# A change to a kernel

A Trainium2 kernel in raw Bass. Each change is traced through the code before it is run; then its result is given, and at the end why.

## The inputs

From the reference program:

~~~python
D_MODEL = 1024
BATCH = 1
SEQ = 512
DEPTH = 2
HEAD_DIM = 64
GM_GROUPS = 4
GM_CHUNK = 128
GM_WIDTH = GM_GROUPS * HEAD_DIM
DA_HEADS = 4
DA_QK_DIM = HEAD_DIM // 2
DA_V_DIM = HEAD_DIM
DA_QK_WIDTH = DA_HEADS * 2 * DA_QK_DIM
DA_WIDTH = DA_HEADS * DA_V_DIM
NSA_HEADS = 8
NSA_KV_GROUPS = 2
NSA_WIDTH = NSA_HEADS * HEAD_DIM
NSA_KV_WIDTH = NSA_KV_GROUPS * HEAD_DIM
CMP_LEN = 32
CMP_STRIDE = 16
CMP_HIDDEN = 256
SLC_LEN = 64
SLC_TOPK = 16
WIN = 512
FORCE_BONUS = 1000.0
Q_BLOCK = 128
SLC_Q_BLOCK = 64
D_FF = 2816
ROPE_THETA = 10000.0
EPS = 1e-6
N_MOD = 9
D_MIX = GM_WIDTH + DA_WIDTH + NSA_WIDTH
IN_WIDTHS = (GM_WIDTH, GM_WIDTH,
             DA_QK_WIDTH, DA_QK_WIDTH, DA_WIDTH,
             NSA_WIDTH, NSA_KV_WIDTH, NSA_KV_WIDTH, NSA_KV_WIDTH,
             NSA_KV_WIDTH, NSA_KV_WIDTH, NSA_KV_WIDTH, 3 * NSA_HEADS)
D_IN = 2 * GM_WIDTH + 2 * DA_QK_WIDTH + DA_WIDTH + NSA_WIDTH + 6 * NSA_KV_WIDTH + 3 * NSA_HEADS
DEPTH_2 = 1
D_MIX_2 = D_MODEL
def setup_inputs(seed=0):
    out = dict(first_inputs(seed))
    for name, value in second_inputs(seed + 1).items():
        if name != "x":
            out[name + "_2"] = value
    return out
def setup_inputs(seed=0):
    import zlib
    import numpy as np
    out = dict(_drawn_inputs(seed))
    spreads = {}
    factors = {'gm_ln_g': 5.217, 'da_lambda': 8.0, 'da_sub_g': 4.984, 'nsa_cmp_pe': 28.253}
    for name, (base, spread) in spreads.items():
        noise = np.random.default_rng([zlib.crc32(name.encode()), seed]).standard_normal(out[name].shape)
        drawn = base * np.exp(spread * noise) if base else spread * noise
        out[name] = __import__('jax').numpy.asarray(drawn.astype(out[name].dtype))
    for name, factor in factors.items():
        out[name] = (out[name] * factor).astype(out[name].dtype)
    return out
~~~

## The kernel

This version passes the check below. Parts that the changes do not touch are left out, as marked.

~~~python
import math
from contextlib import ExitStack
import numpy as np
import concourse.bass as bass
from concourse import mybir
F32 = mybir.dt.float32
U32 = mybir.dt.uint32
F32R = mybir.dt.float32r
BF16 = mybir.dt.bfloat16
ALU = mybir.AluOpType
ACT = mybir.ActivationFunctionType
X = mybir.AxisListType.X
P = 128
D = 1024
S = 512
L = 2
KD = D // P
TT = S // P
# ... lines 19 to 25 left out
ALPHA = 2 ** 0.25
# ... lines 27 to 30 left out
C_IDENT, C_ONES, C_BLK, C_MASK, C_ROTD, C_ROTN = 0, 128, 256, 384, 512, 640
# ... lines 32 to 45 left out
    def add(self, ins):
        ins.then_inc(self.sem, 1)
        self.n += 1
# ... lines 49 to 58 left out
def semaphores(nc, ctx, names, stage):
    sems = {}
# ... lines 61 to 63 left out
        sems[n] = own if many else own[0]
# ... lines 65 to 69 left out
class Handover:
    def __init__(self):
        self.before, self.now = None, None
    def take(self, nc, stage, names):
        ctx = ExitStack()
        self.now = (ctx, semaphores(nc, ctx, names, stage))
        return self.now[1]
# ... lines 77 to 82 left out
        self.before = self.now
# ... lines 84 to 99 left out
        M = T.sems.take(nc, "first", "lc_c lc_silu lc_const lc_x*2 lc_par m_row*8 m_dot m_ch m_pre n_sq n_sum n_root n_rstd "
                                "w_in*4 w_hi w_lo")
# ... lines 102 to 177 left out
S_SEMS = "w_in*2 w_hi w_lo w_mm "
Q_SEMS = "n_sq n_acc n_sum n_root n_rstd "
class Stream:
    def __init__(self, nc, T, M, first):
        self.nc, self.T, self.M, self.first = nc, T, M, first
# ... lines 183 to 191 left out
            pe.sem_inc(self.M["w_mm"], 4)
# ... lines 193 to 197 left out
    def round(self, act, i, j):
        act.wait_ge(self.M["w_in"][j % 2], i * 32 + 16 * (j // 2) + 16)
        act.wait_ge(self.M["w_mm"], i * 4 + j + 1)
        self.nc.scalar.activation(self.T.whi[:, j % 4], self.T.wraw[:, j % 2], ACT.Copy).then_inc(self.M["w_hi"], 1)
# ... lines 202 to 229 left out
def keep_busy(nc, T, pe, out, n, width=S):
    for _ in range(n):
        nc.tensor.matmul(out[:, 0:width], T.const[:, C_IDENT:C_IDENT + P], T.const[:, 0:width], start=True, stop=True,
                         skip_group_check=True)
class Sums:
    def __init__(self, nc, T, M, acc, sq, ps):
        self.nc, self.T, self.M, self.acc, self.sq, self.ps = nc, T, M, acc, sq, ps
# ... lines 237 to 242 left out
    def add(self, pool, o):
        pool.wait_ge(self.M["n_sq"], o + 1)
        if o >= 2:
            pool.wait_ge(self.M["n_acc"], o - 1)
        self.nc.gpsimd.tensor_tensor(self.acc, self.acc, self.sq[:, o % 2], ALU.add).then_inc(self.M["n_acc"], 1)
# ... lines 248 to 253 left out
    def root(self, act):
        act.wait_ge(self.M["n_sum"], 1)
        self.nc.scalar.activation(self.T.root[:, :], self.ps[:, 0:TT], ACT.Sqrt, bias=self.T.eps[:, 0:1]).then_inc(self.M["n_root"], 1)
    def rstd(self, dve):
        dve.wait_ge(self.M["n_root"], 1)
        widen(self.nc, self.T, dve, self.M["n_rstd"])
    def spread(self, pe):
        spread(self.nc, self.T, pe, self.M["n_rstd"], self.T.psN)
def token_sums(nc, T, out, x, first, last):
    for t in range(TT):
        mm = nc.tensor.matmul(out[:, t:t + 1], x[:, t * P:(t + 1) * P], T.const[:, C_ONES:C_ONES + 1],
                              start=first and t == 0, stop=last and t == TT - 1, skip_group_check=True)
    return mm
def widen(nc, T, dve, sem):
    nc.vector.reciprocal(T.inv[:, :], T.root[:, :]).then_inc(sem, 1)
    dve.wait_ge(sem, 1)
    wide = T.wide[:, :].rearrange("p (t m) -> p t m", t=TT)
    for a in range(2):
        nc.vector.tensor_copy(wide[:, 2 * a:2 * a + 2], T.inv[:, 2 * a:2 * a + 2].unsqueeze(2).to_broadcast([P, 2, P])
                              ).then_inc(sem, 1)
def spread(nc, T, pe, sem, out):
    for t in range(TT):
        pe.wait_ge(sem, t // 2 + 2)
        mm = nc.tensor.matmul(out[:, t * P:(t + 1) * P], T.wide[:, t * P:(t + 1) * P], T.const[:, C_IDENT:C_IDENT + P],
                              start=True, stop=True, skip_group_check=True)
    return mm
N_SEMS = "n_u n_hi n_lo "
def norm_split(nc, T, M, u, hi, lo, gain, shift, act=None, dve=None):
# ... lines 282 to 300 left out
        nc.vector.tensor_tensor(lo[:, k], x[:, k], hi[:, k].bitcast(F32), ALU.subtract).then_inc(M["x_lo"], 1)
# ... lines 302 to 305 left out
def ffn(nc, T, layer, which):
# ... lines 307 to 311 left out
    EARLY = 0 if which else 7
# ... lines 313 to 317 left out
    with ExitStack() as ctx:
        M = T.sems.take(nc, f"ffn{which}", FFN_SEMS)
        sb = lambda n, s, t=F32: ctx.enter_context(nc.sbuf_tensor(n + T.tag + str(which), s, t))
# ... lines 321 to 329 left out
        c3.enter_context(nc.sbuf_tensor("f_hold" + T.tag + str(which), [P, 2 * (KF - KL), S], F32R))
        sg = sb("f_sg", [P, 2, S])
# ... lines 332 to 340 left out
        psD = ctx.enter_context(nc.psum_tensor("f_psD" + T.tag + str(which), [P, 2, S], F32))
        W = Stream(nc, T, M, layer * LAYER_T + (FFN_T + PROJ_T + OUT_T if which else 0))
# ... lines 343 to 510 left out
def proj_mix(nc, T, layer):
    with ExitStack() as ctx:
        M = T.sems.take(nc, "proj_mix", N_SEMS + S_SEMS + "n_h p_rope p_wt p_tmm p_tout z_act z_dve "
                                "r_w r_rot r_t1 r_rope r_ch r_var r_root r_tri r_vn r_gelu r_sq r_sg r_y r_sig "
                                "c_w1 c_pe c_zero c_mm1 c_silu c_turn c_hid c_mm2 c_k c_rot")
        sb = lambda n, s, t=F32: ctx.enter_context(nc.sbuf_tensor(n + T.tag, s, t))
# ... lines 517 to 520 left out
        st = sb("r_st", [P, 3, 16])
# ... lines 522 to 532 left out
        W = Stream(nc, T, M, layer * LAYER_T + FFN_T)
        psZ = ctx.enter_context(nc.psum_tensor("p_psZ" + T.tag, [P, 2, S], F32))
        psT = ctx.enter_context(nc.psum_tensor("p_psT" + T.tag, [P, 2, S], F32))
# ... lines 536 to 549 left out
        with nc.Block() as block:
# ... lines 551 to 727 left out
            def _(dve):
# ... lines 729 to 748 left out
                for t in range(TT):
                    for c, (c0, cn) in enumerate(chunks):
                        dve.wait_ge(M["p_tmm"], 2 * t + c + 1)
                        nc.vector.tensor_copy(T.tok[:, t, c0:c0 + cn], psT[:, c, 0:cn]).then_inc(M["p_tout"], 1)
# ... lines 753 to 773 left out
                nc.vector.tensor_scalar(st[:, 1], st[:, 1], 1.0 / HD, EPS, ALU.mult, ALU.add).then_inc(M["r_var"], 1)
# ... lines 775 to 819 left out
        T.sems.leave()
def soft_attention(nc, T):
# ... lines 822 to 826 left out
    SLOTS, LAG = 4, 3
# ... lines 828 to 840 left out
    with ExitStack() as ctx:
        M = T.sems.take(nc, "soft_attention", "a_s a_nm a_e a_rc a_pr a_ch a_t a_te a_td a_pv a_o "
                                "a_cs a_cm a_ce a_cp a_ct a_cte a_gate b_sq b_sum b_mean b_root b_wide b_mm b_y")
        sb = lambda n, s: ctx.enter_context(nc.sbuf_tensor(n + T.tag, s, F32))
# ... lines 845 to 854 left out
        root = sb("a_root", [P, 16])
        rstd = sb("a_rstd", [P, 16])
# ... lines 857 to 860 left out
        psS = ctx.enter_context(nc.psum_tensor("a_psS" + T.tag, [P, 2, 2, S], F32))
        psT = ctx.enter_context(nc.psum_tensor("a_psT" + T.tag, [P, 2, S], F32))
        psO = ctx.enter_context(nc.psum_tensor("a_psO" + T.tag, [P, S], F32))
# ... lines 864 to 867 left out
        with nc.Block() as block:
            @block.sync
            def _(sp):
                T.sems.zero_before(sp)
# ... lines 872 to 980 left out
            def _(act):
                def exps(g):
# ... lines 983 to 986 left out
                    for h in range(2):
# ... lines 988 to 990 left out
                        nc.scalar.activation(pb[:, g % SLOTS, h, 0:n], psS[:, g % 2, h, 0:n], ACT.Exp,
                                             bias=nm[:, g % SLOTS, h:h + 1], scale=1.0,
                                             accum_out=total).then_inc(M["a_e"], 1)
                def take_turned(g):
# ... lines 995 to 999 left out
                    nc.scalar.activation(PT[:, v % 2, s, 0, 0:i + 1, :].rearrange("p k q -> p (k q)"),
                                         psT[:, n % 2, 0:(i + 1) * P], ACT.Copy).then_inc(M["a_te"], 1)
                for g in range(G + LAG):
# ... lines 1003 to 1011 left out
                    if u == 5 and 1 - DA_TILES <= t <= 0:
                        n = t + DA_TILES - 1
                        act.wait_ge(M["a_o"], n + 1)
                        nc.scalar.activation(sq[:, n], oT[:, n], ACT.Square).then_inc(M["b_sq"], 1)
                    if t == 1 and u == 0:
                        act.wait_ge(M["b_mean"], 1)
                        nc.scalar.activation(root[:, :], root[:, :], ACT.Sqrt, bias=T.eps[:, 0:1]).then_inc(M["b_root"], 1)
# ... lines 1019 to 1033 left out
            def _(dve):
# ... lines 1035 to 1048 left out
                def weights(g):
# ... lines 1050 to 1060 left out
                    else:
                        nc.vector.reciprocal(rc[:, q], sm[:, q]).then_inc(M["a_rc"], 1)
                def take_turned(g):
# ... lines 1064 to 1068 left out
                    nc.vector.tensor_copy(PT[:, v % 2, s, 1, 0:i + 1, :].rearrange("p k q -> p (k q)"),
                                          psT[:, n % 2, 0:(i + 1) * P]).then_inc(M["a_td"], 1)
                def cmp_maxima(t):
# ... lines 1072 to 1082 left out
                    nc.vector.tensor_tensor(csv, csv, top, ALU.subtract).then_inc(M["a_cm"], 1)
# ... lines 1084 to 1095 left out
                def out(t):
                    dve.wait_ge(M["a_pv"], TT * (t + 1))
                    to = oT[:, t] if t < DA_TILES else T.y[:, 4 + t - DA_TILES]
                    nc.vector.tensor_copy(to, psO[:, :]).then_inc(M["a_o"], 1)
                def da_mean():
# ... lines 1101 to 1103 left out
                    nc.vector.tensor_tensor(root[:, :], root[:, :], inv[:, :], ALU.mult).then_inc(M["b_mean"], 1)
# ... lines 1105 to 1138 left out
        T.sems.leave()
def out_proj(nc, T, at):
    with ExitStack() as ctx:
        M = T.sems.take(nc, "out_proj", S_SEMS + Q_SEMS + "x_hi x_lo o_res o_pre")
        yh = ctx.enter_context(nc.sbuf_tensor("o_yh" + T.tag, [P, KD, S], F32R))
        yl = ctx.enter_context(nc.sbuf_tensor("o_yl" + T.tag, [P, KD, S], F32R))
        acc = ctx.enter_context(nc.sbuf_tensor("o_acc" + T.tag, [P, S], F32))
        sq = ctx.enter_context(nc.sbuf_tensor("o_sq" + T.tag, [P, 2, S], F32))
        pre = ctx.enter_context(nc.sbuf_tensor("o_pre" + T.tag, [P, 16], F32))
        W = Stream(nc, T, M, at)
        ps = ctx.enter_context(nc.psum_tensor("o_ps" + T.tag, [P, 4, S], F32))
        Q = Sums(nc, T, M, acc[:, :], sq, T.psN)
        with nc.Block() as block:
            @block.sync
            def _(sp):
                T.sems.zero_before(sp)
# ... lines 1155 to 1160 left out
            def _(act):
                W.ahead(act=act)
                for k in range(KD):
                    nc.scalar.activation(yh[:, k], T.y[:, k], ACT.Copy).then_inc(M["x_hi"], 1)
                W.round(act, 0, 3)
                nc.scalar.activation(pre[:, 0:1], T.eps[:, 0:1], ACT.Sqrt).then_inc(M["o_pre"], 1)
# ... lines 1167 to 1183 left out
            def _(pe):
# ... lines 1185 to 1187 left out
                for n in range(2, OUT_T):
                    if n >= 4:
                        pe.wait_ge(M["o_res"], n - 3)
# ... lines 1191 to 1195 left out
            def _(dve):
                split(nc, M, T.y, yh, yl, dve)
                for o in range(KD):
                    dve.wait_ge(M["w_mm"], o + 5)
                    xt = T.xT[:, o]
                    nc.vector.scalar_tensor_tensor(xt, ps[:, o % 4], T.mod[:, o + 40:o + 41], xt, ALU.mult,
                                                   ALU.add).then_inc(M["o_res"], 1)
                Q.rstd(dve)
        T.sems.leave()
Z_TILES = ("G0", "G1", "A0", "A1", "Q0", "K0", "PI0", "PI1", "Q1", "K1", "CH0", "CH1", "GC0", "GC1", "GB0", "GB1")
BY_DVE = ("A0", "A1", "GC0", "GC1", "GB0", "GB1")
MIX_T = 16 + KD
def second_mix(nc, T):
    NZ2 = len(Z_TILES)
# ... lines 1210 to 1217 left out
    for s in range(NZ2):
# ... lines 1219 to 1224 left out
    widths = [P * (i + 1) for i in range(TT)]
    starts = [sum(widths[:i]) for i in range(TT)]
    with ExitStack() as ctx:
# ... lines 1228 to 1234 stand in the diff
        y = sb("m_y", [P, KD, S])
        wt = sb("m_wt", [P, KD, 256])
        tok = sb("m_tok", [P, TT, 256])
        qk = sb("m_qk", [P, 4, S])
        sg = sb("m_sg", [P, 2, S])
        chs = sb("m_chs", [P, 2, S])
        stay = sb("k_stay", [P, 2, sum(widths)])
        take = sb("k_take", [P, 2, sum(widths)])
# ... lines 1243 to 1249 left out
        diag = sb("v_diagb", [P, 2, W31 - TAPS, P])
# ... lines 1251 to 1253 left out
        psZ = ctx.enter_context(nc.psum_tensor("m_psZ", [P, 2, S], F32))
        psS = ctx.enter_context(nc.psum_tensor("k_psS", [P, 2, S], F32))
        psT = ctx.enter_context(nc.psum_tensor("k_psT", [P, 2, S], F32))
        psO = ctx.enter_context(nc.psum_tensor("k_psO", [P, S], F32))
# ... lines 1258 to 1263 stand in the diff
        ident = T.const[:, C_IDENT:C_IDENT + P]
        ones = T.const[:, C_ONES:C_ONES + P]
        c256 = T.const[:, C_BLK256:C_BLK256 + P]
        outs = [psZ[:, 0], psZ[:, 1], psS[:, 0], psS[:, 1]]
# ... lines 1268 to 1275 left out
        with nc.Block() as block:
            @block.sync
            def _(sp):
                T.sems.zero_before(sp)
# ... lines 1280 to 1289 left out
            def _(pe):
# ... lines 1291 to 1342 left out
                for s in range(NZ2 + 1):
# ... lines 1344 to 1368 left out
                    if s == 14:
                        pe.wait_ge(M["v_conv"], 2 * TAPS + 2)
                        pe.wait_ge(M["v_dc"], 4)
                        for a in range(2):
                            mm = nc.tensor.matmul(psD[:, :], c256, h[:, a], start=a == 0, stop=a == 1)
                        mm.then_inc(M["v_mu"], 1)
                    if s == NZ2:
                        pe.wait_ge(M["v_sq"], 2)
                        for a in range(2):
                            mm = nc.tensor.matmul(psD[:, :], c256, sg[:, a], start=a == 0, stop=a == 1)
# ... lines 1379 to 1382 left out
                W.pair(pe, psZ, xh, xl, M["x_lo"], NZ2, KD, ORDER)
                pe.wait_ge(M["k_sig"], 2 * U)
                for o in range(2, KD):
                    if o >= 4:
# ... lines 1387 to 1401 stand in the diff
                def taken_from(name, out, func=ACT.Copy):
                    if name[0] == "V":
                        act.wait_ge(M["v_tmm"], int(name[1]) + 1)
                        src = bank(name)[:, 0:256]
                    else:
                        act.wait_ge(M["w_mm"], Z_TILES.index(name) + 5)
                        src = bank(name)
                    nc.scalar.activation(out, src, func).then_inc(M["z_act"], 1)
                def odds(un):
# ... lines 1411 to 1414 left out
                    for out, sign in ((stay, -scale), (take, scale)):
                        nc.scalar.activation(out[:, hd % 2, cols], psS[:, un % 2, 0:widths[i]], ACT.Sigmoid,
                                             scale=sign).then_inc(M["k_sig"], 1)
                def take_turned(un):
# ... lines 1419 to 1422 left out
                    nc.scalar.activation(PT[:, 0:i + 1, i * P:(i + 1) * P],
                                         psT[:, un % 2, 0:(i + 1) * P].rearrange("p (k q) -> p k q", q=P),
                                         ACT.Copy).then_inc(M["k_te"], 1)
                def diags(lo, hi):
                    for n in range(lo, hi):
                        a, tap = divmod(n, W31 - TAPS)
                        w = q1[:, Q_CAW + 31 * a + TAPS + tap:Q_CAW + 31 * a + TAPS + tap + 1]
                        nc.scalar.activation(diag[:, a, tap], ident, ACT.Copy, scale=w).then_inc(M["v_diag"], 1)
                def high(k):
                    nc.scalar.activation(xh[:, k], y[:, k], ACT.Copy).then_inc(M["x_hi"], 1)
                for k in range(KD):
                    act.wait_ge(M["x_f"], k + 1)
                    nc.scalar.activation(xh[:, k], T.xT[:, k], ACT.Copy).then_inc(M["x_hi"], 1)
                W.round(act, 0, 3)
                diags(0, 2 * (W31 - TAPS))
                for s in range(2, NZ2 + 1):
# ... lines 1439 to 1456 left out
                    if s in (6, 8):
                        a = (s - 6) // 2
                        act.wait_ge(M["v_dmm"], a + 1)
                        nc.scalar.activation(sg[:, a], psD[:, :], ACT.Copy).then_inc(M["v_dc"], 1)
# ... lines 1461 to 1465 left out
                    if s == 15:
                        for a in range(2):
                            act.wait_ge(M["v_cen"], a + 1)
                            nc.scalar.activation(sg[:, a], h[:, a], ACT.Square).then_inc(M["v_sq"], 1)
                act.wait_ge(M["w_mm"], NZ2 + 4)
# ... lines 1471 to 1479 left out
                nc.scalar.activation(T.rstd[:, :], psD[:, :], ACT.Sqrt, bias=T.eps[:, 1:2]).then_inc(M["v_root"], 1)
                act.wait_ge(M["k_o"], 2)
                high(7)
                for a in range(2):
                    act.wait_ge(M["v_nrm"], a + 1)
                    nc.scalar.activation(h[:, a], h[:, a], ACT.Silu, scale=q1[:, Q_NG + a:Q_NG + a + 1],
# ... lines 1486 to 1500 stand in the diff
                for buf, pad in ((u, PADA), (pin, PADP), (sumA, PADP), (sumB, PADP)):
                    nc.gpsimd.memset(buf[:, :, 0:pad], 0.0).then_inc(M["v_pad"], 1)
                def add(out, src, a, by):
                    nc.gpsimd.tensor_tensor(out[:, a, PADP:], src[:, a, PADP:], src[:, a, PADP - by:PADP + S - by],
                                            ALU.add).then_inc(M["v_win"], 1)
                W.rest(pool, 0, 3)
                W.rest(pool, 1, 0)
                for s in range(2, NZ2 + 1):
# ... lines 1509 to 1521 left out
                for o in range(KD):
# ... lines 1523 to 1525 left out
                    if 1 <= o < KD - 1:
                        pool.wait_ge(M["o_res"], o + 1)
                        if o >= 2:
                            pool.wait_ge(M["n_acc"], o - 1)
                        nc.gpsimd.tensor_tensor(acc, acc if o >= 2 else T.xT[:, 0], T.xT[:, o],
                                                ALU.add).then_inc(M["n_acc"], 1)
            @block.vector
            def _(dve):
                link = Chain(dve, M["v_ch"])
                def low(k, n):
                    dve.wait_ge(M["x_hi"], KD + n + 1)
                    nc.vector.tensor_tensor(xl[:, k], y[:, k], xh[:, k].bitcast(F32), ALU.subtract).then_inc(M["x_lo"], 1)
                def product(name, out, other):
                    dve.wait_ge(M["w_mm"], Z_TILES.index(name) + 5)
# ... lines 1540 to 1550 left out
                def out(t):
                    dve.wait_ge(M["k_pv"], H * t + H)
                    nc.vector.tensor_copy(y[:, 6 + t], psO[:, :]).then_inc(M["k_o"], 1)
                for k in range(KD + 1):
                    if k < KD:
                        nc.vector.scalar_tensor_tensor(T.xT[:, k], T.xT[:, k], q1[:, Q_FG + k:Q_FG + k + 1],
                                                       T.psN[:, :], ALU.mult, ALU.mult).then_inc(M["x_f"], 1)
                    if k:
                        dve.wait_ge(M["x_hi"], k)
                        nc.vector.tensor_tensor(xl[:, k - 1], T.xT[:, k - 1], xh[:, k - 1].bitcast(F32),
                                                ALU.subtract).then_inc(M["x_lo"], 1)
# ... lines 1562 to 1566 left out
                for s in range(3, NZ2 + 1):
# ... lines 1568 to 1571 left out
                    if s == 13:
                        for a in range(2):
                            dve.wait_ge(M["v_dc"], a + 1)
                            dve.wait_ge(M["v_conv"], 2 * TAPS - 1 + a)
                            nc.vector.tensor_tensor(h[:, a], h[:, a], sg[:, a], ALU.add).then_inc(M["v_conv"], 1)
# ... lines 1577 to 1603 left out
                    if s == 11:
# ... lines 1605 to 1614 left out
                        for n, rows, a in parts:
                            nc.vector.tensor_tensor(pooled[rows, a, 0:16], first[rows, a], pin[rows, a, PADP:PADP + 16],
                                                    ALU.subtract).then_inc(M["v_pool"], 1)
# ... lines 1618 to 1631 left out
                    if s == 15:
                        dve.wait_ge(M["v_mu"], 1)
                        for a in range(2):
                            nc.vector.tensor_tensor(h[:, a], h[:, a], psD[:, :], ALU.subtract).then_inc(M["v_cen"], 1)
                for n, k in enumerate(ORDER[:4]):
                    low(k, n)
                dve.wait_ge(M["v_root"], 1)
                nc.vector.reciprocal(T.rstd[:, :], T.rstd[:, :]).then_inc(M["v_rcp"], 1)
                out(1)
                dve.wait_ge(M["v_rcp"], 1)
                for a in range(2):
                    nc.vector.tensor_tensor(h[:, a], h[:, a], T.rstd[:, :], ALU.mult).then_inc(M["v_nrm"], 1)
# ... lines 1644 to 1658 stand in the diff
    link.add(nc.vector.tensor_tensor(B["cand"].rearrange("p (a b) -> p a b", b=TOP),
                                     T.topv[:, 2 * n].unsqueeze(2).to_broadcast(full),
                                     T.topv[:, 2 * n + 1].unsqueeze(1).to_broadcast(full), ALU.add))
# ... lines 1662 to 1667 left out
    nc.vector.tensor_scalar(B["dif"], B["best"], B["best"][:, 0:1], None, ALU.subtract).then_inc(M["h_dif"], 1)
# ... lines 1669 to 1682 left out
    link(nc.vector.scalar_tensor_tensor(B["key"][:, 0], B["key"][:, 0], float(KEYS), B["key"][:, 1],
# ... lines 1684 to 1687 left out
    link(nc.vector.reciprocal(B["sum"], B["sum"]))
    link(nc.vector.tensor_scalar(T.gates[:, n], B["dif"], B["sum"], None, ALU.mult))
    dve.sem_inc(M["h_pick"], 1)
SLOTS_OWN = 4
def peer(nc, T):
# ... lines 1693 to 1695 left out
    LOW, TOPS, SPARE, OWN = 5, 4, 2, SLOTS_OWN
    EARLY = OWN + SPARE
    SLOT0 = 5
    TOTAL = GROUPS * TOP
    sets = ([(j, PAIR) for j in range(0, FIRST, PAIR)] + [(j, FOUR) for j in range(FIRST, TOTAL - TOP, FOUR)]
            + [(j, 1) for j in range(TOTAL - TOP, TOTAL)])
    ASETS = FIRST // PAIR
# ... lines 1703 to 1709 stand in the diff
        xh, xl, keys, q, scores_kept = T.xh, T.xl, T.keys, T.q, T.kept
        dot, wgt, diag, aid = T.dot, T.wgt, T.diag, T.aid
        rest, st, mv = T.rest, T.st, T.mv
        tmp = q
        lnp = keys[:, :, :].rearrange("p n k -> p (n k)").rearrange("p (a d) -> p a d", a=2)
        r = q[:, :, :].rearrange("p n t -> p (n t)")
        spare = T.xT[:, :, :].rearrange("p (s k) t -> p s (k t)", k=4)
        early = [T.own[:, i] for i in range(OWN)] + [spare[:, i] for i in range(SPARE)]
        late = [T.low[:, i] for i in range(LOW)] + [T.top[:, i] for i in range(TOPS)] + early
        slots = late
        slot_of = [LOW + TOPS + j % EARLY if j < FIRST else (j - FIRST) % len(late) for j in range(TOTAL)]
        turn_of = [slot_of[:j].count(s) for j, s in enumerate(slot_of)]
        user = {}
        earlier = []
# ... lines 1724 to 1733 stand in the diff
        with nc.Block() as block:
            @block.sync
            def _(sp):
                T.sems.zero_before(sp)
                W.ahead(sp=sp)
                for n in range(4, NQ2):
                    W.load(sp, n // 4, n % 4)
                    if n == 5:
                        sp.dma_start(keys[:, :, :], T.d["keys"]).then_inc(M["e_keys"], 16)
                sp.wait_ge(M["e_sc"], NQ2)
# ... lines 1744 to 1748 left out
                    sp.wait_ge(M["g_fin"], TT + c)
                    sp.dma_start(T.d["out"][TT - 1, :, c * S:(c + 1) * S], r[:, c * S:(c + 1) * S]).then_inc(M["g_out"], 16)
                sp.wait_ge(M["g_out"], 16 * (TT + 1))
# ... lines 1752 to 1757 stand in the diff
                        pool.wait_ge(M["g_mm"], earlier[j] + 1)
                    elif j < FIRST:
                        if slot_of[j] >= LOW + TOPS + OWN:
                            pool.wait_ge(M["e_x"], 2 * TT)
                            pool.wait_ge(M["x_lo"], KD)
                    else:
                        pool.wait_ge(M["w_mm"], NQ2 + 4)
# ... lines 1765 to 1767 left out
                    ).then_inc(M["g_uv"][slot_of[j]], 16)
                for n in (3, 4, 5, 6, 7):
                    W.rest(pool, n // 4, n % 4)
                for j in range(EARLY):
                    gather(j)
                for n in range(SLOT0, NQ2):
                    if n + 3 < NQ2:
                        W.rest(pool, (n + 3) // 4, (n + 3) % 4)
                    if n > SLOT0:
                        for j in range(EARLY + PAIR * (n - SLOT0 - 1), min(EARLY + PAIR * (n - SLOT0), FIRST)):
# ... lines 1778 to 1781 left out
            def _(pe):
                W.ahead(pe=pe)
                def scores(n):
                    if n == 0:
                        pe.wait_ge(M["e_keys"], 16)
                    pe.wait_ge(M["e_q"], n + 1)
                    if n >= 2:
                        pe.wait_ge(M["e_top"], n - 1)
                        pe.wait_ge(M["e_sv"], n - 1)
# ... lines 1791 to 1793 left out
                    mm.then_inc(M["e_sc"], 1)
                def turn(n):
                    t, half = divmod(n, 2)
                    pe.wait_ge(M["x_n"], 4 * half + 4)
                    if n >= 2:
                        pe.wait_ge(M["e_xo"], n - 1)
                    for k in range(4):
                        mm = nc.tensor.transpose(psX[:, half, k * P:(k + 1) * P],
                                                 T.xT[:, 4 * half + k, t * P:(t + 1) * P], ident)
                    mm.then_inc(M["e_x"], 1)
                def query(n):
                    pe.wait_ge(M["e_q"], n - 1)
                    W.times(pe, n // 4, n % 4, psQ[:, n % 2], xh, xl)
                def own_row(t):
                    if t >= 2:
# ... lines 1809 to 1815 stand in the diff
                    for k in range(size):
                        j = j0 + k
                        t = j // (PH * TOP)
                        if j % (PH * TOP) == 0:
                            own_row(t)
# ... lines 1821 to 1827 stand in the diff
                                mm.then_inc(M["g_end"], 1)
                        mm.then_inc(M["g_mm"], 1)
                for n in range(3):
                    nc.tensor.matmul(psS[:, 1], ident, T.const[:, 0:S], start=True, stop=True)
                W.pair(pe, psQ, xh, xl, M["x_lo"])
# ... lines 1833 to 1850 left out
            def _(act):
                W.ahead(act=act)
                def query(n):
                    act.wait_ge(M["w_mm"], n + 5)
                    if n >= 2:
                        act.wait_ge(M["e_sc"], n - 1)
                    nc.scalar.activation(q[:, n % 2], psQ[:, n % 2], ACT.Copy).then_inc(M["e_q"], 1)
                def keep(n):
                    act.wait_ge(M["e_top"], n + 1)
                    nc.scalar.activation(scores_kept[:, n], psS[:, n % 2, 2 * P:4 * P], ACT.Copy).then_inc(M["e_sv"], 1)
                def turned(n):
                    t, half = divmod(n, 2)
                    act.wait_ge(M["e_x"], n + 1)
                    nc.scalar.activation(xtok[:, t, half * S:(half + 1) * S], psX[:, half], ACT.Copy).then_inc(M["e_xo"], 1)
# ... lines 1865 to 1878 left out
                for k in range(KD):
                    act.wait_ge(M["x_t"], k + 1)
                    nc.scalar.activation(T.xT[:, k], tmp[:, k % 2], ACT.Identity,
                                         scale=T.q1[:, Q_L1G + k:Q_L1G + k + 1],
                                         bias=T.q1[:, Q_L1B + k:Q_L1B + k + 1]).then_inc(M["x_n"], 1)
                    act.wait_ge(M["x_n"], k + 1)
                    nc.scalar.activation(xh[:, k], T.xT[:, k], ACT.Copy).then_inc(M["x_hi"], 1)
# ... lines 1886 to 1892 left out
                for n in range(3, NQ2 + 1):
                    query(n - 1)
                    if n + 3 < NQ2:
                        W.round(act, (n + 3) // 4, (n + 3) % 4)
# ... lines 1897 to 1908 left out
                for n in range(FIRST // TOP, GROUPS):
                    if n + 2 < GROUPS:
                        exponents(n + 2)
                    for i, s in enumerate(fours(n)):
                        weights(s)
                        if i == 1 and n % PH == 0 and n >= PH:
                            act.wait_ge(M["g_st"], n // PH)
                            nc.scalar.activation(mv[:, 2:3], mv[:, 1:2], ACT.Sqrt, bias=T.eps[:, 1:2]).then_inc(M["g_rt"], 1)
# ... lines 1917 to 1923 stand in the diff
                link = Chain(dve, M["e_ch"])
                def best(n, ts, sc):
# ... lines 1926 to 1940 left out
                def fresh(n):
                    dve.wait_ge(M["e_sc"], n + 1)
                    best(n, (0, 1), [psS[:, n % 2, t * P:(t + 1) * P] for t in range(2)])
                    dve.sem_inc(M["e_top"], 1)
                def kept(u):
                    t, n = divmod(u, NQ2)
                    if u == 0:
                        dve.wait_ge(M["e_sv"], NQ2)
                    best(n, (2 + t,), [scores_kept[:, n, t * P:(t + 1) * P]])
                def dots(s):
                    j0, size = sets[s]
                    if j0 == 0:
                        dve.wait_ge(M["e_xo"], 2 * TT)
                    for k in range(size):
                        j = j0 + k
                        u = slots[slot_of[j]][:, 0:D]
                        landed(dve, j)
                        nc.vector.tensor_tensor_reduce(u, u, xtok[:, j // (PH * TOP)], 1.0, 0.0, ALU.mult, ALU.add,
# ... lines 1959 to 1966 left out
                def final(t):
                    dve.wait_ge(M["g_mm"], PH * TOP * (t + 1))
                    if t == 0:
                        dve.wait_ge(M["g_ln"], 16)
# ... lines 1971 to 1983 stand in the diff
                    link(nc.vector.tensor_tensor(r, r, lnp[:, 0], ALU.mult))
                    nc.vector.tensor_tensor(r, r, lnp[:, 1], ALU.add).then_inc(M["g_fin"], 1)
                def last_final():
# ... lines 1987 to 1995 stand in the diff
                    nc.vector.scalar_tensor_tensor(mv[:, 2:3], mv[:, 0:1], -1.0, mv[:, 3:4], ALU.mult,
                                                   ALU.mult).then_inc(M["g_row"], 1)
# ... lines 1998 to 2014 stand in the diff
                                                ALU.subtract).then_inc(M["x_lo"], 1)
                nc.vector.tensor_scalar(aid[:, :], ident, ALPHA, None, ALU.mult).then_inc(M["g_al"], 1)
# ... lines 2017 to 2040 left out
def build(nc, d):
    T = Tensors()
    T.d = d
    T.sems = Handover()
    with ExitStack() as ctx:
        sb = lambda n, s: ctx.enter_context(nc.sbuf_tensor(n, s, F32))
        T.const = sb("const", [P, C_ALL])
        T.xT = sb("xT", [P, KD, S])
        T.q1 = sb("q1", [P, Q_ALL])
        T.eps = sb("eps", [P, 16])
        T.zero = sb("zero", [P, P])
        with ExitStack() as cw:
            T.wraw = cw.enter_context(nc.sbuf_tensor("wraw", [P, 2, D], F32))
            T.whi = cw.enter_context(nc.sbuf_tensor("whi", [P, 4, D], F32R))
            T.wlo = cw.enter_context(nc.sbuf_tensor("wlo", [P, 4, D], F32R))
# ... lines 2056 to 2063 stand in the diff
                T.xtok = s2("xtok", [P, TT, D])
                T.kept = s2("e_kept", [P, 2 * PH, 2 * P])
                T.own = s2("g_own", [P, SLOTS_OWN, 2 * D])
                T.diag = s2("g_diagb", [P, 4, 4, P])
# ... lines 2068 to 2074 left out
                T.aid = s2("g_aid", [P, P])
                small = 0
                T.B = {}
                for n, shape, t in (("ti", [2, TOP], F32), ("cand", [TOP * TOP], F32), ("rest", [TOP * TOP], F32),
# ... lines 2079 to 2082 left out
                    small += -(-math.prod(shape) // 8) * 8
                T.dot = s2("g_dotb", [P, 4, 4])
                T.wgt = s2("g_wgtb", [P, 4, 4])
                T.st = s2("g_stb", [P, 2, 6])
                T.mv = s2("g_mvb", [P, 4])
                even = -(small + 56) % 64
                s2("g_even", [P, even + 64])
                small += 56 + even + 64
# ... lines 2091 to 2097 stand in the diff
    with ExitStack() as c1:
        s1 = lambda n, s: c1.enter_context(nc.sbuf_tensor(n, s, F32))
        T.crow = s1("crow", [P, D])
        T.par = s1("par", [P, P_ALL])
        T.mod = s1("mod", [P, 80])
        T.gain = s1("gain", [P, 32])
        T.raw = s1("raw", [P, 112])
        T.lam = s1("lam", [P, 16])
        first_modulation(nc, T)
        for layer in range(L):
            T.tag = str(layer)
            ffn(nc, T, layer, 0)
            with ExitStack() as c2:
                s2 = lambda n, s: c2.enter_context(nc.sbuf_tensor(n + T.tag, s, F32))
                T.z = s2("z", [P, NZ, S])
                T.tok = s2("tok", [P, TT, NTOK + 8])
                T.kcmp = s2("kcmp", [P, 64])
                T.vcmp = s2("vcmp", [64, P])
                T.maskb = c2.enter_context(nc.sbuf_tensor("maskb" + T.tag, [P, 2 * P], BF16))
# ... lines 2117 to 2132 left out
    for at, cos, sin, half in ((C_ROTD, C_COSD, C_SIND, 16), (C_ROTN, C_COSN, C_SINN, 32)):
# ... lines 2134 to 2244 left out
~~~

## The check

Each version is built for the chip and then run in the instruction-level simulator with its race detector on. The run must end, and the outputs must be finite and agree with the reference within bounds. A version can fail by a data race, a semaphore race, a deadlock, NaN or inf, wrong values, a read of memory that it has not written, or a refusal by the build. The simulator fills memory that was never written with NaN and refuses most reads of bytes that still belong to an earlier tile.

## Change 1, to the kernel above

~~~diff
--- before.py
+++ after.py
@@ -1228,7 +1228,7 @@
         M = T.sems.take(nc, "second_mix", S_SEMS + "x_f x_hi x_lo p_wt v_tmm z_act z_dve "
                                 "v_w v_pad v_diag v_ch v_conv v_dmm v_dc v_win v_pool v_mu v_cen v_sq v_var v_root v_rcp "
                                 "v_nrm v_sc v_y k_c k_s k_sig k_scan k_w k_t k_te k_pv k_o "
-                                "o_res n_acc l_mu l_cen l_sq l_sum l_root l_r")
+                                "o_first o_piv o_low o_res n_acc n_sqa l_mu l_msb l_cen l_sq l_sum l_var l_pre l_root n_rstd")
         sb = lambda n, s, t=F32: ctx.enter_context(nc.sbuf_tensor(n, s, t))
         xh = sb("m_xh", [P, KD, S], F32R)
         xl = sb("m_xl", [P, KD, S], F32R)
@@ -1258,6 +1258,8 @@
         psD = T.psN
         cp = u[:, :, PADA - PADC:]
         acc = tok[:, 0:2].rearrange("p t d -> p (t d)")
+        sqa = tok[:, 2:4].rearrange("p t d -> p (t d)")
+        colsq, colmu, mu2 = psT[:, 0, 0:TT], psT[:, 0, TT:2 * TT], T.eps[:, 12:12 + TT]
         q1 = T.q1
         W = Stream(nc, T, M, L * LAYER_T)
         h, pooled, ch = y[:, 0:2], y[:, 2:4], y[:, 4:6]
@@ -1387,15 +1389,23 @@
                         pe.wait_ge(M["o_res"], o - 3)
                     n = NZ2 + o
                     W.times(pe, n // 4, n % 4, outs[o % 4], xh, xl)
-                pe.wait_ge(M["v_root"], 1)
+                    if o == 2:
+                        pe.wait_ge(M["v_root"], 1)
+                        pe.wait_ge(M["o_first"], 1)
+                        nc.tensor.matmul(psD[:, :], ones, T.xT[:, 0], start=True, stop=True).then_inc(M["o_piv"], 1)
                 pe.wait_ge(M["n_acc"], KD - 2)
-                nc.tensor.matmul(psD[:, :], ones, acc, start=True, stop=False)
+                nc.tensor.matmul(psO[:, :], ones, acc, start=True, stop=False)
+                pe.wait_ge(M["n_sqa"], KD - 2)
+                token_sums(nc, T, colsq, sqa, True, False)
+                token_sums(nc, T, colmu, acc, False, False)
                 pe.wait_ge(M["o_res"], KD)
-                nc.tensor.matmul(psD[:, :], ones, T.xT[:, KD - 1], start=False, stop=True).then_inc(M["l_mu"], 1)
-                for k in range(KD):
-                    pe.wait_ge(M["l_sq"], k + 1)
-                    nc.tensor.matmul(psT[:, 0], ones, sg[:, k % 2], start=k == 0, stop=k == KD - 1).then_inc(M["l_sum"], 1)
-                keep_busy(nc, T, pe, psT[:, 1], 4)
+                nc.tensor.matmul(psO[:, :], ones, T.xT[:, KD - 1], start=False, stop=True).then_inc(M["l_mu"], 1)
+                token_sums(nc, T, colmu, T.xT[:, KD - 1], False, False)
+                pe.wait_ge(M["l_sq"], KD)
+                token_sums(nc, T, colsq, sg[:, (KD - 1) % 2], False, True).then_inc(M["l_sum"], 1)
+                keep_busy(nc, T, pe, psT[:, 1], 3)
+                spread(nc, T, pe, M["n_rstd"], T.psN)
+                keep_busy(nc, T, pe, psT[:, 1], 2)
             @block.scalar
             def _(act):
                 W.ahead(act=act)
@@ -1486,15 +1496,19 @@
                                          bias=q1[:, Q_NB + a:Q_NB + a + 1]).then_inc(M["v_y"], 1)
                     act.wait_ge(M["v_y"], a + 1)
                     high(a)
-                for n in range(NZ2 + 4, MIX_T + 3):
-                    W.round(act, n // 4, n % 4)
-                for k in range(KD):
-                    act.wait_ge(M["l_cen"], k + 1)
-                    if k >= 2:
-                        act.wait_ge(M["l_sum"], k - 1)
-                    nc.scalar.activation(sg[:, k % 2], T.xT[:, k], ACT.Square).then_inc(M["l_sq"], 1)
-                act.wait_ge(M["l_sum"], KD)
-                nc.scalar.activation(T.rstd[:, :], psT[:, 0], ACT.Sqrt, bias=T.eps[:, 1:2]).then_inc(M["l_root"], 1)
+                nc.scalar.activation(T.eps[:, 4:5], T.eps[:, 0:1], ACT.Sqrt).then_inc(M["l_pre"], 1)
+                for o in range(KD):
+                    n = NZ2 + 4 + o
+                    if n < MIX_T + 3:
+                        W.round(act, n // 4, n % 4)
+                    act.wait_ge(M["o_res"], o + 1)
+                    if o >= 3:
+                        act.wait_ge(M["n_sqa"], o - 2)
+                    nc.scalar.activation(sg[:, o % 2] if o else sqa, T.xT[:, o], ACT.Square).then_inc(M["l_sq"], 1)
+                act.wait_ge(M["l_mu"], 1)
+                nc.scalar.activation(T.mean[:, :], psO[:, :], ACT.Copy).then_inc(M["l_msb"], 1)
+                act.wait_ge(M["l_var"], 2)
+                nc.scalar.activation(T.root[:, :], T.root[:, :], ACT.Sqrt, bias=T.eps[:, 1:2]).then_inc(M["l_root"], 1)
             @block.gpsimd
             def _(pool):
                 W.ahead(pool=pool)
@@ -1644,15 +1658,39 @@
                 for n, k in enumerate(ORDER):
                     if n >= 4:
                         low(k, n)
-                for o in range(KD):
+                tile_mean = -float(D // P)
+                dve.wait_ge(M["w_mm"], NZ2 + 5)
+                nc.vector.scalar_tensor_tensor(T.xT[:, 0], T.xT[:, 0], ALPHA, outs[0], ALU.mult,
+                                               ALU.add).then_inc(M["o_first"], 1)
+                dve.wait_ge(M["o_piv"], 1)
+                nc.vector.scalar_tensor_tensor(T.xT[:, 0], psD[:, :], tile_mean, T.xT[:, 0], ALU.mult,
+                                               ALU.add).then_inc(M["o_res"], 1)
+                for o in range(1, KD):
+                    nc.vector.scalar_tensor_tensor(T.xT[:, o], psD[:, :], tile_mean / ALPHA, T.xT[:, o], ALU.mult,
+                                                   ALU.add).then_inc(M["o_low"], 1)
+                for o in range(1, KD):
+                    if o >= 2:
+                        dve.wait_ge(M["l_sq"], o)
+                        if o >= 3:
+                            dve.wait_ge(M["n_sqa"], o - 2)
+                        nc.vector.tensor_tensor(sqa, sqa, sg[:, (o - 1) % 2], ALU.add).then_inc(M["n_sqa"], 1)
                     dve.wait_ge(M["w_mm"], NZ2 + o + 5)
+                    dve.wait_ge(M["o_low"], o)
                     xt = T.xT[:, o]
                     nc.vector.scalar_tensor_tensor(xt, xt, ALPHA, outs[o % 4], ALU.mult, ALU.add).then_inc(M["o_res"], 1)
-                dve.wait_ge(M["l_mu"], 1)
-                for k in range(KD):
-                    nc.vector.tensor_tensor(T.xT[:, k], T.xT[:, k], psD[:, :], ALU.subtract).then_inc(M["l_cen"], 1)
+                def center(k):
+                    nc.vector.tensor_tensor(T.xT[:, k], T.xT[:, k], T.mean[:, :], ALU.subtract).then_inc(M["l_cen"], 1)
+                dve.wait_ge(M["l_sum"], 1)
+                nc.vector.tensor_copy(mu2, colmu).then_inc(M["l_var"], 1)
+                dve.wait_ge(M["l_var"], 1)
+                link(nc.vector.tensor_tensor(mu2, mu2, mu2, ALU.mult))
+                nc.vector.tensor_tensor(T.root[:, :], colsq, mu2, ALU.subtract).then_inc(M["l_var"], 1)
+                dve.wait_ge(M["l_msb"], 1)
+                center(0)
                 dve.wait_ge(M["l_root"], 1)
-                nc.vector.reciprocal(T.rstd[:, :], T.rstd[:, :]).then_inc(M["l_r"], 1)
+                widen(nc, T, dve, M["n_rstd"])
+                center(1)
+                center(2)
         T.sems.leave()
 def choose(nc, T, B, link, dve, M, n):
     full = [P, TOP, TOP]
@@ -1703,7 +1741,7 @@
     CHOSEN = {9: 1, 13: 2}
     fours = lambda n: [s for s in range(ASETS, len(sets)) if sets[s][0] // TOP == n]
     with ExitStack() as ctx:
-        M = T.sems.take(nc, "peer", S_SEMS + f"x_t x_n x_hi x_lo e_keys e_q e_sc e_sv e_top e_ch e_x e_xo g_uv*{LOW + TOPS + EARLY} "
+        M = T.sems.take(nc, "peer", S_SEMS + f"x_t x_n x_hi x_lo e_keys e_q e_sc e_sv e_top e_ch e_x e_xo x_c x_cp g_uv*{LOW + TOPS + EARLY} "
                                 "g_dot g_gelu g_w g_diag g_mm g_ln g_al g_ch g_st g_cp g_rt g_fin g_out g_end g_row h_dif h_exp h_pick")
         W = Stream(nc, T, M, L * LAYER_T + MIX_T)
         B, xtok = T.B, T.xtok
@@ -1724,10 +1762,11 @@
         for j, s in enumerate(slot_of):
             earlier.append(user.get(s))
             user[s] = j
-        psF = ctx.enter_context(nc.psum_tensor("g_psF", [P, 2, 2, S], F32))
+        psF = ctx.enter_context(nc.psum_tensor("g_psF", [P, 3, S], F32))
         psQ = ctx.enter_context(nc.psum_tensor("e_psQ", [P, 2, S], F32))
         psS = ctx.enter_context(nc.psum_tensor("e_psS", [P, 2, S], F32))
-        psX = psF[:, 1]
+        banks = ((T.psN[:, :], psF[:, 0]), (psF[:, 1], psF[:, 2]))
+        psX = psF[:, 1:3]
         ident = T.const[:, C_IDENT:C_IDENT + P]
         def landed(eng, j):
             eng.wait_ge(M["g_uv"][slot_of[j]], 16 * turn_of[j] + 16)
@@ -1752,6 +1791,8 @@
             @block.gpsimd
             def _(pool):
                 W.ahead(pool=pool)
+                for k in range(4, KD):
+                    nc.gpsimd.tensor_tensor(T.xT[:, k], T.xT[:, k], T.mean[:, :], ALU.subtract).then_inc(M["x_cp"], 1)
                 def gather(j):
                     pool.wait_ge(M["h_pick"], j // TOP + 1)
                     if earlier[j] is not None:
@@ -1809,7 +1850,7 @@
                         pe.wait_ge(M["g_cp"], t - 1)
                     pe.wait_ge(M["e_xo"], 2 * TT)
                     for c in range(2):
-                        nc.tensor.matmul(psF[:, t % 2, c], aid[:, :], xtok[:, t, c * S:(c + 1) * S], start=True,
+                        nc.tensor.matmul(banks[t % 2][c], aid[:, :], xtok[:, t, c * S:(c + 1) * S], start=True,
                                          stop=False, skip_group_check=True)
                 def experts(s):
                     j0, size = sets[s]
@@ -1821,7 +1862,7 @@
                         landed(pe, j)
                         pe.wait_ge(M["g_diag"], j + 1)
                         for c in range(2):
-                            mm = nc.tensor.matmul(psF[:, t % 2, c], diag[:, s % 4, k],
+                            mm = nc.tensor.matmul(banks[t % 2][c], diag[:, s % 4, k],
                                                   slots[slot_of[j]][:, D + c * S:D + (c + 1) * S], start=False,
                                                   stop=j % (PH * TOP) == PH * TOP - 1, skip_group_check=True)
                             if j == TOTAL - 1 and c == 0:
@@ -1917,7 +1958,7 @@
                 act.wait_ge(M["g_st"], TT)
                 nc.scalar.activation(mv[:, 2:3], mv[:, 1:2], ACT.Sqrt, bias=T.eps[:, 1:2]).then_inc(M["g_rt"], 1)
                 act.wait_ge(M["g_row"], 1)
-                nc.scalar.activation(r[:, S:2 * S], psF[:, (TT - 1) % 2, 1], ACT.Identity, bias=mv[:, 2:3],
+                nc.scalar.activation(r[:, S:2 * S], banks[(TT - 1) % 2][1], ACT.Identity, bias=mv[:, 2:3],
                                      scale=mv[:, 3:4]).then_inc(M["g_row"], 1)
             @block.vector
             def _(dve):
@@ -1971,13 +2012,13 @@
                     else:
                         dve.wait_ge(M["g_out"], 16 * t)
                     for c in range(2):
-                        link.add(nc.vector.bn_stats(st[:, c], psF[:, t % 2, c]))
+                        link.add(nc.vector.bn_stats(st[:, c], banks[t % 2][c]))
                     link.wait()
                     nc.vector.bn_aggr(mv[:, 0:2], st[:, :, :]).then_inc(M["g_st"], 1)
                     dve.wait_ge(M["g_rt"], t + 1)
                     link(nc.vector.reciprocal(mv[:, 3:4], mv[:, 2:3]))
                     for c in range(2):
-                        nc.vector.tensor_scalar(r[:, c * S:(c + 1) * S], psF[:, t % 2, c], mv[:, 0:1], mv[:, 3:4],
+                        nc.vector.tensor_scalar(r[:, c * S:(c + 1) * S], banks[t % 2][c], mv[:, 0:1], mv[:, 3:4],
                                                 ALU.subtract, ALU.mult).then_inc(M["g_ch"], 1)
                     dve.wait_ge(M["g_ch"], 2 * t + 2)
                     dve.sem_inc(M["g_cp"], 1)
@@ -1987,9 +2028,9 @@
                     t = TT - 1
                     dve.wait_ge(M["g_out"], 16 * t)
                     dve.wait_ge(M["g_end"], 1)
-                    link.add(nc.vector.bn_stats(st[:, 0], psF[:, t % 2, 0]))
+                    link.add(nc.vector.bn_stats(st[:, 0], banks[t % 2][0]))
                     dve.wait_ge(M["g_mm"], TOTAL)
-                    link(nc.vector.bn_stats(st[:, 1], psF[:, t % 2, 1]))
+                    link(nc.vector.bn_stats(st[:, 1], banks[t % 2][1]))
                     nc.vector.bn_aggr(mv[:, 0:2], st[:, :, :]).then_inc(M["g_st"], 1)
                     dve.wait_ge(M["g_rt"], t + 1)
                     link(nc.vector.reciprocal(mv[:, 3:4], mv[:, 2:3]))
@@ -1998,17 +2039,23 @@
                     for c in range(2):
                         half = r[:, c * S:(c + 1) * S]
                         if c == 0:
-                            link(nc.vector.tensor_scalar(half, psF[:, t % 2, 0], mv[:, 0:1], mv[:, 3:4],
+                            link(nc.vector.tensor_scalar(half, banks[t % 2][0], mv[:, 0:1], mv[:, 3:4],
                                                          ALU.subtract, ALU.mult))
                         else:
                             dve.wait_ge(M["g_row"], 2)
                         link(nc.vector.tensor_tensor(half, half, lnp[:, 0, c * S:(c + 1) * S], ALU.mult))
                         nc.vector.tensor_tensor(half, half, lnp[:, 1, c * S:(c + 1) * S], ALU.add).then_inc(M["g_fin"], 1)
                 for k in range(KD + 1):
+                    if k == 1:
+                        nc.vector.tensor_tensor(T.xT[:, 3], T.xT[:, 3], T.mean[:, :], ALU.subtract).then_inc(M["x_c"], 1)
                     if k < KD:
                         if k >= 2:
                             dve.wait_ge(M["x_n"], k - 1)
-                        nc.vector.tensor_tensor(tmp[:, k % 2], T.xT[:, k], T.rstd[:, :], ALU.mult).then_inc(M["x_t"], 1)
+                        if k == 3:
+                            dve.wait_ge(M["x_c"], 1)
+                        if k >= 4:
+                            dve.wait_ge(M["x_cp"], k - 3)
+                        nc.vector.tensor_tensor(tmp[:, k % 2], T.xT[:, k], T.psN[:, :], ALU.mult).then_inc(M["x_t"], 1)
                     if k:
                         dve.wait_ge(M["x_hi"], k)
                         nc.vector.tensor_tensor(xl[:, k - 1], T.xT[:, k - 1], xh[:, k - 1].bitcast(F32),
@@ -2056,8 +2103,9 @@
             T.rstd = cw.enter_context(nc.sbuf_tensor("rstd", [P, S], F32))
             T.wide = T.rstd
             T.root, T.inv = T.eps[:, 4:8], T.eps[:, 8:12]
-            T.psN = cw.enter_context(nc.psum_tensor("psN", [P, S], F32))
+            T.psN = ctx.enter_context(nc.psum_tensor("psN", [P, S], F32))
             first_block(nc, T)
+            T.mean = cw.enter_context(nc.sbuf_tensor("mean", [P, S], F32))
             second_mix(nc, T)
             with ExitStack() as c2:
                 s2 = lambda n, s, t=F32: c2.enter_context(nc.sbuf_tensor(n, s, t))
@@ -2091,7 +2139,7 @@
                 T.xh = s2("e_xh", [P, KD, S], F32R)
                 T.xl = s2("e_xl", [P, KD, S], F32R)
         T.low = sb("g_low", [P, 5, 2 * D])
-        sb("g_hold", [P, S + TT * D + 4096 + SLOTS_OWN * 2 * D + 2048 + 2048 + 1024 + 3072 + 256 + 128 + small])
+        sb("g_hold", [P, 2 * S + TT * D + 4096 + SLOTS_OWN * 2 * D + 2048 + 2048 + 1024 + 3072 + 256 + 128 + small])
         T.top = sb("g_top", [P, 4, 2 * D])
         peer(nc, T)
 def first_block(nc, T):
~~~

### Trace

1. Hunks in order.
 - `second_mix` semaphores: `l_r` goes, and `o_first o_piv o_low n_sqa l_msb l_var l_pre n_rstd` come.
 - Aliases: `sqa` = `tok[:, 2:4]`, `colsq`/`colmu` = columns 0:4 and 4:8 of `psT` bank 0, `mu2` = `T.eps[:, 12:16]`.
 - PE: a pivot matmul into `psD`, the mean into `psO`, token sums, then `spread` into `T.psN`.
 - ACT: squares per tile, `T.mean`, and the root in `T.root`.
 - DVE: pivot subtraction, running `sqa`, variance, `widen`, centring of tiles 0 to 2.
 - `peer`: `x_c`, `x_cp`; `psF` is three banks; `banks` uses `T.psN`; Pool centres tiles 4 to 7 and DVE tile 3.
 - `build`: `psN` moves to `ctx`, `T.mean` is new, `g_hold` has `2 * S`.

2. Semaphore totals. `second_mix` has 5+7+15+12+15 = 54. `peer` has 5+14+15+18 = 52. Together 106 of the 256 on the core, of which some are reserved, so both stages fit.

3. PSUM space. In `second_mix`: `psZ` 2, `psS` 2, `psT` 2, `psO` 1, `psN` 1, giving 8. In `peer`: `psN` 1, `psF` 3, `psQ` 2, `psS` 2, giving 8. Both are full but legal.

4. Can the pivot deadlock? PE runs the pair (tiles 0 and 1), then o=2, then waits `v_root` 1 and `o_first` 1. DVE gives `o_first` after `w_mm` NZ2+5, which tile 0 raises in the pair. DVE waits `o_piv` and gives `o_res` 1. PE at o=4 waits `o_res` 1, and by then `o_piv` has fired. `psD` was last read by ACT's Sqrt, which `v_root` covers. No cycle.

5. Pivot arithmetic. The old code subtracted `psD` directly as the mean, so the `ones` block carries 1/D. `tile_mean` = -8 gives minus the mean of tile 0. Tiles 1 to 7 receive -8/ALPHA times `psD` and are then multiplied by ALPHA, so every tile shifts by the same token constant. Layer norm cancels it. `o_low` for tile o is the o-th increment and `dve.wait_ge(M["o_low"], o)` matches it. The DVE write of `xT[:, 0]` after PE reads it is held by `o_piv`.

6. Squares. ACT o=0 writes `sqa`, o=1 `sg[1]`, o=2 `sg[0]`, and o=3 `sg[1]` after `n_sqa` 1. DVE at o=2 waits `l_sq` 2, adds `sg[1]` and gives 1. A middle trip: ACT o=4 needs `n_sqa` 2, which DVE gives at o=3 from `sg[0]` (tile 2). Last: ACT o=7 needs 5; DVE at o=7 waits `l_sq` 7 and `n_sqa` 5 and gives 6. PE waits `KD - 2` = 6, then adds tile 7 from `sg[1]` after `l_sq` 8. All eight tiles enter once.

7. Could ACT's delayed rounds stall PE? Round NZ2+4+o now follows `o_res` >= o, while PE tile NZ2+4+o needs `o_res` >= o+1 anyway. Its `w_mm` need is tile NZ2+o done, which earlier trips give. Rounds are still 20 to 26, as before. The Pool lines 1523 to 1525 are left out; nothing ACT or DVE newly waits for comes from Pool, and no cycle shows in the printed lines.

8. Does `sqa` overwrite live tokens? ACT waited `k_o` 2, DVE's `out(1)` waited `k_pv` 2H, so the value products have finished. `psO` is reused after `n_acc` 6, whose chain passes DVE's copy in `out(1)`.

9. Two sums share `psT` bank 0. Only the first `colsq` matmul has start, which clears the bank's bits. Columns 1 to 3 of `colsq` and all of `colmu` then overwrite, since their bits are clear, as the Trainium skill (PSUM) describes for disjoint columns; the later matmuls add. Does `colmu` need a stop? The same page says `last_mm` has no effect, and `skip_group_check=True` is set. DVE reads the bank after `l_sum` 1, the last matmul into it. The later `keep_busy` writes bank 1. No collision.

10. `T.root`: `l_pre` writes column 4 of `eps` on ACT and nobody waits for `l_pre`. DVE writes `T.root` after `l_sum`, which follows `l_sq` 8 from later ACT instructions. ACT's queue is strict FIFO by the Trainium skill, and its completions carry that chain. `mu2` is copied (`l_var` 1), waited, squared through `link`, and then subtracted; one PSUM operand each. ACT waits `l_var` 2, and DVE waits `l_root` 1 before `widen`. Result E[x²]−mu², with the pivot keeping cancellation small.

11. `widen` gives `n_rstd` 1, 2, 3; `spread` waits 2, 2, 3, 3. `psN` was last read by DVE's `o_low` instructions, far earlier on the chain. Wide columns times identity put each token's rstd on every partition. `T.wide` is `T.rstd`, whose last reader was DVE before `v_nrm`, which ACT waited for.

12. Centring. `center(0)` waits `l_msb` 1 after `l_sum`, which implies `n_acc` 6 and `l_sq` 8, so Pool, ACT and PE have read `xT`. Tiles 1 and 2 follow. In `peer`, tile 3 carries `x_c`, needed at k=3; Pool gives `x_cp` 1 to 4, and k=4 to 7 wait k-3 = 1 to 4. Each tile is centred once. Are `T.mean` and `psN` visible across the block? `second_mix` already opens by reading `T.psN` with no wait in its DVE body, so the block boundary must order stages in the passing code.

13. `psN` in `peer` is overwritten by `own_row(0)` after `e_xo` 8. That needs transposes after `x_n` 8, and those ACT steps waited `x_t` 8, so DVE's last read of `psN` is done. `psX` is `psF[:, 1:3]`, the odd token tiles' pair, with the same `e_xo` guard; t=2 returns to `psN` behind `g_cp` 1. In `last_final`, DVE reads `psF` bank 1 while PE may still write bank 2: separate banks.

14. SBUF aliasing. `T.low` is 10240 words = `wraw` 2048 + `whi` 4096 + `wlo` 4096. Next come `rstd` 512 and `mean` 512, which `2 * S` in `g_hold` covers, so `T.top` still falls on `xh`/`xl` (8192 words). Growth is 2 KiB per partition. `C_ALL`, `Q_ALL` and other sizes are left out, so no total can be formed.

15. Forecast: every printed handoff counts out. The riskiest new access is the overwrite of `T.psN` by the expert accumulation, closed by `pe.wait_ge(M["e_xo"], 2 * TT)`. What remains is unseen space and hidden lines. A pass is expected.

Verdict before the run: it passes the check (chance of passing: 82 in 100).

### Result

The version passed the check. It also gave the right result on a Trainium2 chip.

## Why change 1 passed

A near version failed with a data race:

~~~text
PsumBankConflict: PSUM bank conflict (core 0): Activation READ(k_psO) and the earlier DVE READ(k_psO) both use PSUM bank 7, partitions 0-31, and nothing orders them: the earlier instruction is DVE instruction #1645 and engine Activation is only synchronized with DVE instructions through #1644.
Prior Instruction I-15530 : DVE TensorTensor wait:S[second_mix_l_mu]>=1 out=[dt.float32@xT_set:[[4096, 128], [1, 512]]] in=[dt.float32@xT_set:[[4096, 128], [1, 512]], dt.float32@k_psO_set:[[512, 128], [1, 512]]] op=AluOpType.subtract  update:S[second_mix_l_cen]++1
[cut]
~~~

From that version to this one:

~~~diff
--- before.py
+++ after.py
@@ -1680,7 +1680,5 @@
                     nc.vector.scalar_tensor_tensor(xt, xt, ALPHA, outs[o % 4], ALU.mult, ALU.add).then_inc(M["o_res"], 1)
                 def center(k):
-                    nc.vector.tensor_tensor(T.xT[:, k], T.xT[:, k], psO[:, :], ALU.subtract).then_inc(M["l_cen"], 1)
-                dve.wait_ge(M["l_mu"], 1)
-                center(0)
+                    nc.vector.tensor_tensor(T.xT[:, k], T.xT[:, k], T.mean[:, :], ALU.subtract).then_inc(M["l_cen"], 1)
                 dve.wait_ge(M["l_sum"], 1)
                 nc.vector.tensor_copy(mu2, colmu).then_inc(M["l_var"], 1)
@@ -1688,7 +1686,9 @@
                 link(nc.vector.tensor_tensor(mu2, mu2, mu2, ALU.mult))
                 nc.vector.tensor_tensor(T.root[:, :], colsq, mu2, ALU.subtract).then_inc(M["l_var"], 1)
-                center(1)
+                dve.wait_ge(M["l_msb"], 1)
+                center(0)
                 dve.wait_ge(M["l_root"], 1)
                 widen(nc, T, dve, M["n_rstd"])
+                center(1)
                 center(2)
         T.sems.leave()
~~~

The change gives `psO` a new ACT reader: after `l_mu` 1, `nc.scalar.activation(T.mean[:, :], psO[:, :], ACT.Copy)` copies the mean out. The easiest break is a second engine reading that bank at the same time.

In the near version `center(k)` subtracted `psO[:, :]` itself, and `center(0)` waited only for `l_mu` 1. ACT's copy waits for the same value, so neither read waits for the other. The message names that pair: DVE instruction I-15530, a subtract reading `k_psO` with `wait:S[second_mix_l_mu]>=1`, against an Activation READ of bank 7, with Activation synchronized with DVE only through #1644.

The rule is on the Trainium skill's PSUM page: two engines on one bank and quadrant at once collide, reads against reads included. The checker's message agrees.

Here `center` reads `T.mean[:, :]`, which is SBUF, and `dve.wait_ge(M["l_msb"], 1)` stands before `center(0)`. After the mean matmuls only ACT reads `psO`, in that one instruction. The same wait makes the copy complete before DVE reads `T.mean`; `center(1)` and `center(2)` follow it in DVE order. The near version's `center(1)` and `center(2)` also read `psO` without `l_msb`; the message does not name them.

The trace in hindsight. The forecast was right. Step 12 comes nearest: it gives the `l_msb` wait before `center(0)`, but for tile readers only. It never asks whether ACT and DVE both read `psO`, the risk the near run showed, and the last step names the `T.psN` overwrite as the riskiest access instead.

One false detail, in step 10: "one PSUM operand each". The square `mu2, mu2, mu2` has none; the copy and the subtraction have one each. The limit still holds.

Step 12's "the block boundary must order stages in the passing code" is a guess, made with part of the DVE body left out. Steps 7 and 14 rest on left-out lines too. The pass settles these doubts for this build: stage handover, Pool's hidden lines and SBUF space.

To carry over. When a change adds an engine that copies a PSUM result to SBUF, list every other engine's read of that bank and check that it is either ordered with the copy or moved to the SBUF copy behind the copy's semaphore; a shared wait on the producer does not order two readers.
